# A change to a kernel

A Trainium2 kernel in Tile. Each change is traced through the code before it is run; then its result is given, and at the end why.

## The inputs

From the reference program:

~~~python
D_MODEL = 2048
BATCH = 1
SEQ = 256
DEPTH = 1
HEAD_DIM = 128
A_Q_HEADS = 8
A_KV_HEADS = 2
A_REP = A_Q_HEADS // A_KV_HEADS
WINDOW = 128
BLOCK = 128
B_HEADS = 4
D_FF = 5632
ROPE_THETA = 10000.0
EPS = 1e-6
NEG_INF = -1e30
A_Q = A_Q_HEADS * HEAD_DIM
A_KV = A_KV_HEADS * HEAD_DIM
A_WIDTH = A_Q
B_QK = B_HEADS * 2 * HEAD_DIM
B_V = B_HEADS * 2 * HEAD_DIM
B_WIDTH = B_V
GATE_W = 2 * D_MODEL
W_IN_COLS = A_Q + 2 * A_KV + 2 * B_QK + B_V + GATE_W
SPLITS = tuple(np.cumsum([A_Q, A_KV, A_KV, B_QK, B_QK, B_V, D_MODEL])[:].tolist())
kernel_name = "hybrid_gated_window_gqa_diff_attn_macaron"
_drawn_inputs = setup_inputs
def setup_inputs(seed: int = 0) -> dict:
    key = jax.random.key(seed)
    ks = jax.random.split(key, 24)
    L = DEPTH
    def nrm(k, shape, fan_in):
        return jax.random.normal(k, shape, jnp.float32) * (fan_in ** -0.5)
    def gain(k, dim):
        return 1.0 + 0.05 * jax.random.normal(k, (L, dim), jnp.float32)
    return {
        "x": jax.random.normal(ks[0], (BATCH, SEQ, D_MODEL), jnp.float32),
        "ffn1_pre_g": gain(ks[1], D_MODEL),
        "ffn1_w_gate": nrm(ks[2], (L, D_MODEL, D_FF), D_MODEL),
        "ffn1_w_up": nrm(ks[3], (L, D_MODEL, D_FF), D_MODEL),
        "ffn1_w_down": nrm(ks[4], (L, D_FF, D_MODEL), D_FF),
        "ffn1_post_g": gain(ks[5], D_MODEL),
        "mix_pre_g": gain(ks[6], D_MODEL),
        "w_in": nrm(ks[7], (L, D_MODEL, W_IN_COLS), D_MODEL),
        "gate_bias": 0.01 * jax.random.normal(ks[8], (L, GATE_W), jnp.float32),
        "sink_logit": 0.5 * jax.random.normal(ks[9], (L, A_Q_HEADS), jnp.float32),
        "lambda_q1": 0.1 * jax.random.normal(ks[10], (L, HEAD_DIM), jnp.float32),
        "lambda_k1": 0.1 * jax.random.normal(ks[11], (L, HEAD_DIM), jnp.float32),
        "lambda_q2": 0.1 * jax.random.normal(ks[12], (L, HEAD_DIM), jnp.float32),
        "lambda_k2": 0.1 * jax.random.normal(ks[13], (L, HEAD_DIM), jnp.float32),
        "subln_g": gain(ks[14], 2 * HEAD_DIM),
        "w_proj_a": nrm(ks[15], (L, A_WIDTH, D_MODEL), A_WIDTH),
        "w_proj_b": nrm(ks[16], (L, B_WIDTH, D_MODEL), B_WIDTH),
        "w_out": nrm(ks[17], (L, D_MODEL, D_MODEL), D_MODEL),
        "mix_post_g": gain(ks[18], D_MODEL),
        "ffn2_pre_g": gain(ks[19], D_MODEL),
        "ffn2_w_gate": nrm(ks[20], (L, D_MODEL, D_FF), D_MODEL),
        "ffn2_w_up": nrm(ks[21], (L, D_MODEL, D_FF), D_MODEL),
        "ffn2_w_down": nrm(ks[22], (L, D_FF, D_MODEL), D_FF),
        "ffn2_post_g": gain(ks[23], D_MODEL),
    }
def setup_inputs(seed=0):
    import zlib
    import numpy as np
    out = dict(_drawn_inputs(seed))
    spreads = {}
    factors = {'gate_bias': 8.0, 'sink_logit': 8.0, 'ffn2_post_g': 3.646}
    for name, (base, spread) in spreads.items():
        noise = np.random.default_rng([zlib.crc32(name.encode()), seed]).standard_normal(out[name].shape)
        drawn = base * np.exp(spread * noise) if base else spread * noise
        out[name] = __import__('jax').numpy.asarray(drawn.astype(out[name].dtype))
    for name, factor in factors.items():
        out[name] = (out[name] * factor).astype(out[name].dtype)
    return out
~~~

## The kernel

This version passes the check below. Parts that the changes do not touch are left out, as marked.

~~~python
import math
from contextlib import ExitStack, nullcontext
import numpy as np
import concourse.bass as bass
import concourse.tile as tile
from concourse import mybir
from concourse.masks import make_identity
from concourse._compat import with_exitstack
F32 = mybir.dt.float32
F32R = mybir.dt.float32r
AF = mybir.ActivationFunctionType
ALU = mybir.AluOpType
AX = mybir.AxisListType
P = 128
D = 2048
SEQ = 256
# ... lines 17 to 21 left out
NC = 512
EPS = 1e-6
SCALE = HD ** -0.5
LAM_INIT = 0.8 - 0.6 * math.exp(-0.3 * 0)
NEG = -1e30
OFF_QA, OFF_KV, OFF_QB, OFF_KB, OFF_VB, OFF_GA, OFF_GB = 0, 1024, 1536, 2560, 3584, 4608, 6656
KU = D // (2 * P)
# ... lines 29 to 37 stand in the diff
    ctx: ExitStack,
    tc: tile.TileContext,
    x, ffn1_pre_g, ffn1_w_gate, ffn1_w_up, ffn1_w_down, ffn1_post_g,
    mix_pre_g, w_in, gate_bias, sink_logit, lambda_q1, lambda_k1, lambda_q2,
    lambda_k2, subln_g, w_proj_a, w_proj_b, w_out, mix_post_g,
    ffn2_pre_g, ffn2_w_gate, ffn2_w_up, ffn2_w_down, ffn2_post_g,
    c_rope, c_mask,
    out,
# ... lines 46 to 76 stand in the diff
        return ap.bitcast(F32)
# ... lines 78 to 84 stand in the diff
    ident_r = const.tile([P, P], F32R, name="ident_r")
    sink = const.tile([P, NQ], F32, name="sink")
# ... lines 87 to 89 left out
    gains = t2()[0:16, 0:P]
    nc.scalar.dma_start(gains, ffn1_pre_g[0].rearrange("(k p) -> k p", p=P))
    make_identity(nc, ident)
    warm = t2p.tile([P, NC], mybir.dt.bfloat16, tag="t2", name=nm("warm"))
    nc.vector.memset(warm, 0.0)
    wacc = acc_tile()
    for _ in range(WARM):
# ... lines 97 to 134 stand in the diff
    def mm3(o, lhi, llo, rhi, rlo, first, last):
        nc.tensor.matmul(o, lhi, rhi, start=first, stop=False)
        nc.tensor.matmul(o, llo, rhi, start=False, stop=False)
        nc.tensor.matmul(o, lhi, rlo, start=False, stop=last)
    deferred = []
    ticker = [None]
    def later(fn, n=1):
        deferred.append([n, fn])
    def pump():
        for d in list(deferred):
            d[0] -= 1
            if d[0] <= 0:
                deferred.remove(d)
                d[1]()
        if ticker[0] is not None:
            try:
                next(ticker[0])
            except StopIteration:
                ticker[0] = None
    def drain():
        while deferred or ticker[0] is not None:
            pump()
    def run_block(start, nu, lhs, after, lag=0, pre=None, tail=None):
        acc = [acc_tile(), acc_tile()]
        for i in range(nu + lag):
            if pre is not None:
                if i == 0:
                    pre(0, 0)
                    if not lag:
                        pre(0, 1)
                if i + 1 < nu:
                    pre(i + 1, 0)
                k = i - lag if lag else i + 1
                if 0 <= k < nu:
                    pre(k, 1)
            if tail is not None and i == nu + lag - 1:
                tail(0, 0)
# ... lines 172 to 187 stand in the diff
        nc.vector.tensor_scalar(v, ss, mul, add, ALU.mult, ALU.add)
        r = small(w, tag + "r")
        nc.gpsimd.tensor_tensor(r, v, mhalf.to_broadcast([P, w]) if w > 1 else mhalf, ALU.pow)
        return r
    xT = {}
    upd = {}
    r_pre = [None, None]
    pre_ss = [None, None]
    def make_xT(gi):
        done = set()
        def pre(u, h):
# ... lines 199 to 201 left out
                lo_of.clear()
            done.add((u, h))
# ... lines 204 to 210 stand in the diff
            if h == 0:
                xT[u] = xTp.tile([P, 2, 2, SEQ], F32R, tag="xT", name=nm("xT"))
            t = xT[u][:, :, :, h * P:(h + 1) * P]
            gs = [gT[:, 16 * gi + 2 * u + j:16 * gi + 2 * u + j + 1] for j in range(2)]
            for j in range(2):
                hi_of[h] = nc.scalar.activation(t[:, 0, j, :], tp[:, j, :], AF.Copy, scale=gs[j])
# ... lines 217 to 222 left out
            if u % 2:
                n = u // 2
                def sq():
                    with queued(hi_of[h]):
                        nc.scalar.activation(t2(), x_sb[h][:, n * NC:(n + 1) * NC], AF.Square,
                                             accum_out=pre_ss[h][:, n:n + 1])
                if n == 3:
                    sq()
                else:
                    later(sq, 2)
            if u == KU - 1:
                s1 = small(1, "pn1")
                nc.vector.reduce_sum(s1, pre_ss[h], axis=AX.X)
                r_pre[h] = rsqrt_of(s1, 1.0 / D, EPS, "pn")
# ... lines 237 to 267 stand in the diff
        else:
            src = acc
        if n < 3:
            nc.scalar.activation(t2(), src, AF.Square, accum_out=ss[:, n:n + 1])
            nc.vector.tensor_tensor(fv, src, gb, ALU.mult)
            if n == 2:
                nc.vector.reduce_sum(ss[:, 3:4], ss[:, 0:3], axis=AX.X)
                nc.vector.tensor_scalar(ss[:, 3:4], ss[:, 3:4], mul, add, ALU.mult, ALU.add)
        else:
            s1, v = small(1, "q1"), small(1, "qv")
            if add_prev:
                nc.vector.scalar_tensor_tensor(t2(), src, 1.0, src, ALU.mult, ALU.mult, accum_out=s1)
            else:
                nc.scalar.activation(t2(), src, AF.Square, accum_out=s1)
            nc.vector.scalar_tensor_tensor(v, s1, mul, ss[:, 3:4], ALU.mult, ALU.add)
            pw = small(1, "qr")
            pi = nc.gpsimd.tensor_tensor(pw, v, mhalf, ALU.pow)
            if add_prev:
                with queued(pi):
                    nc.gpsimd.tensor_tensor(fv, src, gb, ALU.mult)
# ... lines 288 to 366 stand in the diff
    def constants():
        gains2 = t2()[0:34, 0:P]
# ... lines 369 to 372 left out
        mask_f = t2()[:, 0:256].rearrange("p (a b) -> p a b", b=P)
# ... lines 374 to 389 left out
        def gains_T():
            gtp = tp_tile()
# ... lines 392 to 402 stand in the diff
        nc.vector.tensor_scalar_mul(t, t, r_pre[h])
        roper[h] = t
    def rope_apply(acc, h, nh):
        w = nh * HD
        a, b = t2(), t2()
        av = acc[:, 0:w].rearrange("p (n d) -> p n d", d=HD)
        bv = b[:, 0:w].rearrange("p (n d) -> p n d", d=HD)
        tb = roper[h]
        nc.vector.tensor_tensor(a[:, 0:w].rearrange("p (n d) -> p n d", d=HD), av,
                                tb[:, 0:HD].unsqueeze(1).to_broadcast([P, nh, HD]), ALU.mult)
        for q in range(2):
            o = slice(q * 64, q * 64 + 64)
            i = slice(64 - q * 64, 128 - q * 64)
            nc.vector.tensor_tensor(bv[:, :, o], av[:, :, i],
                                    tb[:, HD + q * 64:HD + q * 64 + 64].unsqueeze(1).to_broadcast([P, nh, 64]), ALU.mult)
        nc.vector.tensor_tensor(a[:, 0:w], a[:, 0:w], b[:, 0:w], ALU.add)
        return a
    def split_v(acc, t, h):
        nc.scalar.activation(t[0], acc, AF.Copy, scale=r_pre[h])
# ... lines 422 to 470 stand in the diff
            self.s, self.h, self.hh = s, h, hh
# ... lines 472 to 481 stand in the diff
            e = t2()
            for c in range(2):
                nc.scalar.activation(e[:, c * 256:c * 256 + 256], sc[:, c, :], AF.Exp, bias=nm_[:, c:c + 1],
                                     scale=SCALE, accum_out=rs[:, c:c + 1])
            nc.vector.reciprocal(rc, rs)
            nc.vector.tensor_mul(rc[:, 1:2], rc[:, 1:2], nlam)
            nc.vector.tensor_scalar_mul(e[:, 256:512], e[:, 256:512], rc[:, 1:2])
# ... lines 489 to 500 stand in the diff
            ss = small(1, "bss")
            nc.scalar.activation(o[:, 256:512], pv, AF.Square, accum_out=ss)
            r = rsqrt_of(ss, 1.0 / 256, EPS, "b")
            nc.vector.tensor_scalar_mul(o[:, 0:256], pv, r)
# ... lines 505 to 514 stand in the diff
                g = gT[:, 48 + j:49 + j]
                nc.scalar.activation(t[:, 0, 2 * hh + j, :], tp[:, j, :], AF.Copy, scale=g)
                nc.vector.scalar_tensor_tensor(t[:, 1, 2 * hh + j, :], tp[:, j, :], g, f32(t[:, 0, 2 * hh + j, :]),
                                               ALU.mult, ALU.subtract)
    class ItemA:
        def __init__(self, h, p):
            self.h, self.p = h, p
        def s0(self):
# ... lines 523 to 529 stand in the diff
                mm3(sc[:, i, :], q[:, 0, qi, :], q[:, 1, qi, :], kva["k"][:, 0, g, :], kva["k"][:, 1, g, :], True, False)
                nc.tensor.matmul(sc[:, i, mb * P:(mb + 1) * P], ident_r, mask_r[:, h, :], start=False, stop=True)
            mx, nm_, rs, rc, d = (small(2, t) for t in ("mx", "nm", "rs", "rc", "d"))
            hs = slice(2 * p, 2 * p + 2)
            nc.vector.reduce_max(mx, sc, axis=AX.X)
            nc.vector.scalar_tensor_tensor(nm_, mx, -SCALE, nsink[:, hs], ALU.mult, ALU.min)
            nc.vector.tensor_tensor(d, nm_, sink[:, hs], ALU.add)
            e = t2()
            for i in range(2):
                nc.scalar.activation(e[:, i * 256:i * 256 + 256], sc[:, i, :], AF.Exp, bias=nm_[:, i:i + 1],
                                     scale=SCALE, accum_out=rs[:, i:i + 1])
            es = small(2, "es")
            nc.scalar.activation(es, d, AF.Exp)
            nc.vector.tensor_tensor(rs, rs, es, ALU.add)
            nc.vector.reciprocal(rc, rs)
            for i in range(2):
# ... lines 546 to 559 stand in the diff
            pv = at_tile()[:, 0, :]
# ... lines 561 to 571 stand in the diff
        def s3(self):
            pass
    def pipeline(items, offs):
        n = len(items)
        for t in range(n + offs[-1]):
            for st, o in enumerate(offs):
# ... lines 578 to 630 stand in the diff
def _constants():
    inv = np.float32(10000.0) ** (-np.arange(0, HD, 2, dtype=np.float32) / np.float32(HD))
    ang = np.arange(SEQ, dtype=np.float32)[:, None] * inv[None, :].astype(np.float32)
# ... lines 634 to 639 left out
def kernel(**inputs):
# ... lines 641 to 646 left out
    for name, a in named:
        a = np.ascontiguousarray(a)
        arrays[f"in_{name}"] = a
        args.append(nc.dram_tensor(f"in_{name}", a.shape, mybir.dt.from_np(a.dtype), kind="ExternalInput").ap())
    args.append(nc.dram_tensor("out_0", (1, SEQ, D), F32, kind="ExternalOutput").ap())
# ... lines 652 to 655 left out
~~~

## The check

Each version is built for the chip and then run in the instruction-level simulator with its race detector on. The run must end, and the outputs must be finite and agree with the reference within bounds. A version can fail by a data race, a semaphore race, a deadlock, NaN or inf, wrong values, a read of memory that it has not written, or a refusal by the build. The simulator fills memory that was never written with NaN and refuses most reads of bytes that still belong to an earlier tile. Tile gives a tile its slot at its first write; tiles of one tag take their slots in the order in which the code first writes them, while other ready work may be reordered; a deadlock over slots is found when the kernel is built.

## Change 1, to the kernel above

~~~diff
--- before.py
+++ after.py
@@ -29,9 +29,9 @@
 LAG = 2
 LAG_END = 3
 LA = 2
-SP0, SP1 = 3, 3
-PACE0 = 5
+NS = 2
 AHEAD = 2
+PARTS = ((0, 3), (3, 7), (7, 11))
 WARM = 7
 @with_exitstack
 def encoder_layer(
@@ -46,31 +46,33 @@
 ):
     nc = tc.nc
     const = ctx.enter_context(tc.tile_pool(name="const", bufs=1))
-    xpool = ctx.enter_context(tc.tile_pool(name="xpool", bufs=1))
-    rawp = ctx.enter_context(tc.tile_pool(name="rawp", bufs=4))
-    wp = ctx.enter_context(tc.tile_pool(name="wp", bufs=10))
-    g4p = ctx.enter_context(tc.tile_pool(name="g4p", bufs=20))
+    rawp = ctx.enter_context(tc.tile_pool(name="rawp", bufs=3))
+    wp = ctx.enter_context(tc.tile_pool(name="wp", bufs=6))
+    bigp = ctx.enter_context(tc.tile_pool(name="bigp", bufs=10))
     xTp = ctx.enter_context(tc.tile_pool(name="xTp", bufs=KU))
-    t2p = ctx.enter_context(tc.tile_pool(name="t2p", bufs=6))
-    bcp = ctx.enter_context(tc.tile_pool(name="bcp", bufs=2))
+    t2p = ctx.enter_context(tc.tile_pool(name="t2p", bufs=8))
     sm = ctx.enter_context(tc.tile_pool(name="sm", bufs=4))
-    accp = ctx.enter_context(tc.tile_pool(name="accp", bufs=4, space=bass.MemoryType.PSUM))
-    tpp = ctx.enter_context(tc.tile_pool(name="tpp", bufs=2, space=bass.MemoryType.PSUM))
-    atp = ctx.enter_context(tc.tile_pool(name="atp", bufs=2, space=bass.MemoryType.PSUM))
+    accp = ctx.enter_context(tc.tile_pool(name="accp", bufs=7, space=bass.MemoryType.PSUM))
+    tpp = ctx.enter_context(tc.tile_pool(name="tpp", bufs=1, space=bass.MemoryType.PSUM))
+    drp = ctx.enter_context(tc.tile_pool(name="drp", bufs=1, space=bass.MemoryType.DRAM))
     uid = [0]
     def nm(s):
         uid[0] += 1
         return f"{s}_{uid[0]}"
     def acc_tile():
         return accp.tile([P, NC], F32, tag="acc", name=nm("acc"))
-    def tp_tile():
+    flip = [0]
+    def tp_tile(alt=False):
+        flip[0] ^= 1
+        if alt and flip[0]:
+            return accp.tile([P, 4, P], F32, tag="acc", name=nm("tpa"))
         return tpp.tile([P, 4, P], F32, tag="tp", name=nm("tp"))
     def at_tile():
-        return atp.tile([P, 2, 256], F32, tag="at", name=nm("at"))
-    def t2():
-        return t2p.tile([P, NC], F32, tag="t2", name=nm("t2"))
-    def g4(shape, dt=F32R):
-        return g4p.tile([P] + shape, dt, tag="g4", name=nm("g4"))
+        return accp.tile([P, 2, 256], F32, tag="acc", name=nm("at"))
+    def t2(dt=F32):
+        return t2p.tile([P, NC], dt, tag="t2", name=nm("t2"))
+    def big(shape, dt=F32R):
+        return bigp.tile([P] + shape, dt, tag="big", name=nm("big"))
     def small(w, tag):
         return sm.tile([P, w], F32, tag=tag, name=nm(tag))
     def f32(ap):
@@ -78,7 +80,8 @@
     x_in = x[0]
     out_v = out[0]
     ident = const.tile([P, P], F32, name="ident")
-    x_sb = [xpool.tile([P, D], F32, name=f"x_sb{h}") for h in range(2)]
+    x_sb = [None, None]
+    x_dram = [drp.tile([P, D], F32, name=f"x_dram{h}") for h in range(2)]
     gT = const.tile([P, 50], F32, name="gT")
     rope = const.tile([P, 2, 256], F32, name="rope")
     mask_r = const.tile([P, 2, P], F32R, name="mask_r")
@@ -97,38 +100,68 @@
         nc.tensor.matmul(wacc, warm[:, 0:P], warm, start=True, stop=True)
     nc.gpsimd.memset(mhalf, -0.5)
     units = []
-    def add_block(w, r0, nu, c0):
+    def add_units(w, r0, rows, c0, kinds):
         start = len(units)
-        for u in range(nu):
-            units.append(w[r0 + 256 * u:r0 + 256 * u + 256, c0:c0 + NC])
+        r = r0
+        for k in kinds:
+            n, c = (512, NC) if k == "T" else (256, 2 * NC)
+            units.append((k, w[r:r + n, c0:c0 + c]))
+            r += n
+        assert r == r0 + rows
         return start
+    def add_tall(w, r0, rows, c0):
+        return add_units(w, r0, rows, c0, "T" * (rows // 512))
+    def add_wide(w, r0, rows, c0, ns=0):
+        return add_units(w, r0, rows, c0, "S" * ns + "N" * (rows // 256 - ns)), "S" * ns + "N" * (rows // 256 - ns)
     loaded, emitted = {}, {}
     spill, paced = set(), set()
     lo_of, hi_of = {}, {}
     def queued(ins):
         return nullcontext() if ins is None else tc.issue_after(ins.ins)
+    def load_unit(k, js=None):
+        kind, src = units[k]
+        if k not in loaded:
+            loaded[k] = rawp.tile([P, 4, NC], F32, tag="raw", name=nm("raw"))
+        raw = loaded[k]
+        if kind == "T":
+            src = src.rearrange("(j p) c -> p j c", p=P)
+            for j in js if js is not None else (slice(0, 4),):
+                nc.sync.dma_start(raw[:, j, :], src[:, j, :])
+        elif kind == "N":
+            nc.sync.dma_start(raw.rearrange("p (j c) w -> p j (c w)", c=2),
+                              src.rearrange("(j p) c -> p j c", p=P))
+        else:
+            v = raw.rearrange("p (c j) w -> p j c w", j=2)
+            for j in range(2):
+                nc.sync.dma_start(v[:, 1 - j], src[j * P:(j + 1) * P, :].rearrange("p (c w) -> p c w", c=2))
     def load_upto(i):
         for k in range(len(loaded), min(i + 1, len(units))):
-            loaded[k] = rawp.tile([P, 2, NC], F32, tag="raw", name=nm("raw"))
-            c = units[k].shape[1]
-            dst = loaded[k].rearrange("p a b -> p (a b)").rearrange("p (j c) -> p j c", c=c)
-            src = units[k].rearrange("(j p) c -> p j c", p=P)
-            for j in range(2) if k == 0 else (slice(None),):
-                nc.sync.dma_start(dst[:, j], src[:, j])
+            load_unit(k)
     def emit_upto(i):
         for k in range(len(emitted), min(i + 1, len(units))):
             load_upto(k)
-            raw = loaded[k]
-            if k in spill:
-                hi, lo = g4([2, NC]), g4([2, NC])
-            else:
-                hi = wp.tile([P, 2, NC], F32R, tag="w", name=nm("whi"))
-                lo = wp.tile([P, 2, NC], F32R, tag="w", name=nm("wlo"))
-            for j in range(2) if k == 0 else (slice(0, 2),):
-                nc.scalar.copy(hi[:, j], raw[:, j])
+            raw, kind = loaded[k], units[k][0]
+            def pair(pool=None):
+                if pool is None:
+                    return [wp.tile([P, 4, NC], F32R, tag="w", name=nm("w")) for _ in range(2)]
+                return [big([4, NC]), big([4, NC])]
+            def split(hi, lo, sl):
+                nc.scalar.copy(hi[:, sl], raw[:, sl])
                 with queued(lo_of.get(0) if k in paced else None):
-                    nc.vector.tensor_tensor(lo[:, j], raw[:, j], f32(hi[:, j]), ALU.subtract)
-            emitted[k] = (hi, lo)
+                    nc.vector.tensor_tensor(lo[:, sl], raw[:, sl], f32(hi[:, sl]), ALU.subtract)
+            hi, lo = pair("big" if k in spill else None)
+            if kind != "S":
+                for j in [slice(i, i + 1) for i in range(4)] if k == 0 else [slice(0, 4)]:
+                    split(hi, lo, j)
+                emitted[k] = (hi, lo)
+                continue
+            split(hi, lo, slice(0, 3))
+            nc.vector.tensor_tensor(raw[:, 1::2], raw[:, 1:3], raw[:, 3:4].to_broadcast([P, 2, NC]), ALU.add)
+            nc.vector.tensor_tensor(raw[:, 2], raw[:, 2], raw[:, 1], ALU.add)
+            nc.vector.tensor_tensor(raw[:, 0], raw[:, 0], raw[:, 2], ALU.add)
+            thi, tlo = pair("big")
+            split(thi, tlo, slice(0, 4))
+            emitted[k] = (hi, lo, thi, tlo)
     def weights(k):
         emit_upto(k + LA)
         return emitted[k]
@@ -172,16 +205,62 @@
             for h, u in ((0, i), (1, i - lag)):
                 if not 0 <= u < nu:
                     continue
-                whi, wlo = weights(start + u)
+                whi, wlo = weights(start + u // 2)
                 t = lhs(u, h)
                 for j in range(2):
-                    mm3(acc[h], t[:, 0, j, :], t[:, 1, j, :], whi[:, j, :], wlo[:, j, :],
+                    q = 2 * (u % 2) + j
+                    mm3(acc[h], t[:, 0, j, :], t[:, 1, j, :], whi[:, q, :], wlo[:, q, :],
                         u == 0 and j == 0, u == nu - 1 and j == 1)
                 if u == nu - 1:
-                    after(h, acc[h])
+                    after(h, 0, acc[h])
+            if i % 2:
+                pump()
+    def mm3s(o, t, w, q, first, last):
+        mm3(o, t[0], t[1], w[0][:, q, :], w[1][:, q, :], first, last)
+    def run_wide(block, lhs, forms, after):
+        start, kinds = block
+        ns = kinds.count("S")
+        bank = {}
+        for u, kind in enumerate(kinds):
+            w = weights(start + u)
+            if kind == "S":
+                t = lhs(u, 0), lhs(u, 1)
+                a11, a12, a22 = [(t[h][:, 0, j, :], t[h][:, 1, j, :]) for h, j in ((0, 0), (0, 1), (1, 1))]
+                fm = forms(u)
+                s1, s2, s3, s4 = [(fm[:, 0, i, :], fm[:, 1, i, :]) for i in range(4)]
+                ops = {"P1": (a11, w[0:2], 1), "P2": (a12, w[0:2], 0), "P3": (s4, w[0:2], 2),
+                       "Q5": (s1, w[2:4], 1), "P7": (s3, w[2:4], 3), "P6": (s2, w[2:4], 2), "Q4": (a22, w[2:4], 0)}
+                order = ("P1", "P2", "P6", "Q5", "P3", "P7", "Q4") if u == ns - 1 else \
+                    ("P1", "P2", "P3", "Q5", "P7", "P6", "Q4")
+                for o in order:
+                    if u == 0:
+                        bank[o] = acc_tile()
+                    mm3s(bank[o], *ops[o], u == 0, u == ns - 1)
+                if u == ns - 1:
+                    a, u2, v = t2(), t2(), t2()
+                    nc.scalar.copy(a, bank["P1"])
+                    nc.vector.tensor_tensor(bank["P2"], bank["P2"], a, ALU.add)
+                    nc.vector.tensor_tensor(u2, bank["P6"], a, ALU.add)
+                    nc.vector.tensor_tensor(v, bank["Q5"], u2, ALU.subtract)
+                    nc.vector.tensor_tensor(bank["P3"], bank["P3"], v, ALU.add)
+                    nc.vector.tensor_tensor(u2, bank["P7"], u2, ALU.add)
+                    nc.vector.tensor_tensor(bank["P1"], bank["Q5"], u2, ALU.subtract)
+                    nc.vector.tensor_tensor(bank["Q4"], bank["Q4"], u2, ALU.add)
+            else:
+                if u == 0:
+                    bank.update(zip(("P2", "P3", "P1", "Q4"), [acc_tile() for _ in range(4)]))
+                order = (("P2", 0, 0), ("P3", 0, 1), ("P1", 1, 1), ("Q4", 1, 0)) if ns else \
+                    (("P2", 0, 0), ("P3", 0, 1), ("Q4", 1, 0), ("P1", 1, 1))
+                for o, h, c in order:
+                    t = lhs(u, h)
+                    for j in range(2):
+                        mm3s(bank[o], (t[:, 0, j, :], t[:, 1, j, :]), w, 2 * j + c,
+                             u == 0 and j == 0, u == len(kinds) - 1 and j == 1)
+                    if u == len(kinds) - 1:
+                        after(h, c, bank[o])
             pump()
-    def quad(t, u):
-        return t[:, :, 2 * (u % 2):2 * (u % 2) + 2, :]
+    def half_of(t, u, h):
+        return t[:, :, 2 * (u % 2):2 * (u % 2) + 2, h * P:(h + 1) * P]
     def rsqrt_of(ss, mul, add, tag):
         w = ss.shape[-1]
         v = small(w, tag + "v")
@@ -204,7 +283,7 @@
             if h in upd:
                 with queued(lo_of.get((u - AHEAD, h))):
                     upd[h](u)
-            tp = tp_tile()
+            tp = tp_tile(True)
             for j in range(2):
                 k = 2 * u + j
                 nc.tensor.transpose(tp[:, j, :], x_sb[h][:, k * P:(k + 1) * P], ident)
@@ -237,31 +316,56 @@
         return pre
     def lhs_x(u, h):
         return xT[u][:, :, :, h * P:(h + 1) * P]
-    def split_T(src, n, name_shape):
-        tp = tp_tile()
+    def lhs_of(d, off=0):
+        return lambda u, h: half_of(d[(off + u) // 2], off + u, h)
+    xS = {}
+    def make_forms(ns):
+        for u in range(ns):
+            if u % 2 == 0:
+                fb = big([2, 2, 4, P])
+            xf, sf = t2().rearrange("p (j t) -> p j t", j=2), t2().rearrange("p (f t) -> p f t", f=4)
+            nc.vector.tensor_tensor(xf, f32(xT[u][:, 0]), f32(xT[u][:, 1]), ALU.add)
+            a11, a12, a21, a22 = xf[:, 0, 0:P], xf[:, 1, 0:P], xf[:, 0, P:2 * P], xf[:, 1, P:2 * P]
+            nc.vector.tensor_tensor(sf[:, 0], a21, a22, ALU.subtract)
+            nc.vector.tensor_tensor(sf[:, 1], sf[:, 0], a11, ALU.subtract)
+            nc.vector.tensor_tensor(sf[:, 2], a11, a21, ALU.subtract)
+            nc.vector.tensor_tensor(sf[:, 3], sf[:, 1], a12, ALU.add)
+            xS[u] = fb[:, u % 2]
+            nc.scalar.copy(xS[u][:, 0], sf)
+            nc.vector.tensor_tensor(xS[u][:, 1], sf, f32(xS[u][:, 0]), ALU.subtract)
+    def split_T(src, n, hi, lo, alt=False):
+        tp = tp_tile(alt)
         for j in range(n):
             nc.tensor.transpose(tp[:, j, :], src[:, j * P:(j + 1) * P], ident)
-        t = g4(name_shape)
-        nc.scalar.copy(t[:, 0, :, :], tp[:, 0:n, :])
-        nc.vector.tensor_tensor(t[:, 1, :, :], tp[:, 0:n, :], f32(t[:, 0, :, :]), ALU.subtract)
-        return t
+        nc.scalar.copy(hi, tp[:, 0:n, :])
+        nc.vector.tensor_tensor(lo, tp[:, 0:n, :], f32(hi), ALU.subtract)
+    def split_T4(src, t, h, alt=False):
+        split_T(src, 4, t[:, 0, :, h * P:(h + 1) * P], t[:, 1, :, h * P:(h + 1) * P], alt)
     def load_bc(src):
-        t = bcp.tile([P, NC], F32, tag="bc", name=nm("bc"))
+        t = t2()
         nc.sync.dma_start(t, src.partition_broadcast(P))
         return t
     def post_norm(f, r, h, final):
         def add_cols(c0, w):
             nc.vector.scalar_tensor_tensor(
-                x_sb[h][:, c0:c0 + w], f[h][c0 // (2 * NC)][:, c0 % (2 * NC):c0 % (2 * NC) + w],
-                r, x_sb[h][:, c0:c0 + w], ALU.mult, ALU.add)
+                x_sb[h][:, c0:c0 + w], f[h][:, c0:c0 + w], r, x_sb[h][:, c0:c0 + w], ALU.mult, ALU.add)
         if final:
             for c0, w in ((0, NC), (NC, NC), (2 * NC, NC), (3 * NC, NC // 2), (3 * NC + NC // 2, NC // 2)):
                 add_cols(c0, w)
                 nc.sync.dma_start(out_v[h * P:(h + 1) * P, c0:c0 + w], x_sb[h][:, c0:c0 + w])
         else:
-            upd[h] = lambda u: add_cols(u * 256, 256)
+            def step(u):
+                add_cols(u * 256, 256)
+                if u % 4 == 3:
+                    c = slice((u - 3) * 256, (u + 1) * 256)
+                    nc.gpsimd.dma_start(x_dram[h][:, c], x_sb[h][:, c])
+            upd[h] = step
+    def reload_x(src):
+        for h in range(2):
+            x_sb[h] = big([D], F32)
+            nc.gpsimd.dma_start(x_sb[h], src[h])
     def finish_f(acc, f, gb, ss, h, n, add_prev, mul, add, final):
-        fv = f[h][n // 2][:, (n % 2) * NC:(n % 2) * NC + NC]
+        fv = f[h][:, n * NC:(n + 1) * NC]
         if add_prev:
             nc.vector.tensor_tensor(fv, acc, fv, ALU.add)
             src = fv
@@ -288,79 +392,108 @@
             else:
                 nc.vector.tensor_tensor(fv, src, gb, ALU.mult)
             post_norm(f, pw, h, final)
-    def ffn(post_g, pre, plan, lag, final, tail):
+    def ffn(post_g, pre, plan, lag, final, tail, x_src):
         hT = {}
-        f = [[g4([2 * NC], F32) for _ in range(2)] for _ in range(2)]
+        f = [None, None]
         ss = [small(4, f"fss{h}") for h in range(2)]
-        def lhs_h(off):
-            return lambda u, h: quad(hT[(off + u) // 2, h], off + u)
-        for half, (c_lo, c_hi) in enumerate(((0, 6), (6, 11))):
+        def gate_up(c0, run_gate, run_up):
+            s = {}
+            def gate_after(h, c, acc):
+                s[h, c] = t2()
+                nc.scalar.activation(s[h, c], acc, AF.Silu, scale=r_pre[h])
+            def up_after(h, c, acc):
+                hh = t2()
+                nc.vector.scalar_tensor_tensor(hh, acc, r_pre[h], s[h, c], ALU.mult, ALU.mult)
+                def tr():
+                    if c0 + c not in hT:
+                        hT[c0 + c] = big([2, 4, SEQ])
+                    split_T4(hh, hT[c0 + c], h)
+                later(tr, 1)
+            run_gate(gate_after)
+            run_up(up_after)
+        for part, (c_lo, c_hi) in enumerate(PARTS):
             for c in range(c_lo, c_hi):
-                s = [None, None]
-                def gate_after(h, acc, s=s):
-                    s[h] = t2()
-                    nc.scalar.activation(s[h], acc, AF.Silu, scale=r_pre[h])
-                def up_after(h, acc, s=s, c=c):
-                    hh = t2()
-                    nc.vector.scalar_tensor_tensor(hh, acc, r_pre[h], s[h], ALU.mult, ALU.mult)
-                    def tr():
-                        hT[c, h] = split_T(hh, 4, [2, 4, P])
-                    later(tr, 1)
-                run_block(plan["gate"][c], KU, lhs_x, gate_after, lag if c == 0 else 0, pre if c == 0 else None)
-                run_block(plan["up"][c], KU, lhs_x, up_after)
-            nu = 2 * (c_hi - c_lo)
-            for n in range(4):
-                gb = load_bc(post_g[0, n * NC:(n + 1) * NC]) if half == 1 else None
-                last = half == 1 and n == 3
-                def down_after(h, acc, n=n, gb=gb, last=last, half=half):
-                    if half == 0:
-                        nc.scalar.copy(f[h][n // 2][:, (n % 2) * NC:(n % 2) * NC + NC], acc)
-                        return
-                    finish_f(acc, f, gb, ss[h], h, n, True, 4.0 / D, 4.0 * EPS, final)
-                run_block(plan["down"][half][n], nu, lhs_h(2 * c_lo), down_after, (LAG_END if final else LAG) if last else 0,
-                          tail=tail if last else None)
+                if c == 0:
+                    gate_up(0, lambda a: run_block(plan["gate"][0], KU, lhs_x, a, lag, pre),
+                            lambda a: run_block(plan["up"][0], KU, lhs_x, a))
+                    make_forms(NS)
+                elif c % 2:
+                    gate_up(c, lambda a: run_wide(plan["gate"][c], lhs_x, xS.get, a),
+                            lambda a: run_wide(plan["up"][c], lhs_x, xS.get, a))
+            xlast = part == len(PARTS) - 1
+            def down_after(h, c, acc, n, gb):
+                if part == 0:
+                    if f[h] is None:
+                        f[h] = big([D], F32)
+                    nc.scalar.copy(f[h][:, (n + c) * NC:(n + c + 1) * NC], acc)
+                elif not xlast:
+                    fv = f[h][:, (n + c) * NC:(n + c + 1) * NC]
+                    nc.vector.tensor_tensor(fv, acc, fv, ALU.add)
+                else:
+                    finish_f(acc, f, gb[c], ss[h], h, n + c, True, 4.0 / D, 4.0 * EPS, final)
+            lhs = lhs_of(hT, 2 * c_lo)
+            for n in (0, 2):
+                if xlast and n == 2:
+                    reload_x(x_src)
+                    for i in range(2):
+                        gb = [load_bc(post_g[0, (n + i) * NC:(n + i + 1) * NC])]
+                        run_block(plan["down"][part, n + i], 2 * (c_hi - c_lo), lhs,
+                                  lambda h, c, acc, i=i, gb=gb: down_after(h, c, acc, 2 + i, gb),
+                                  (LAG_END if final else LAG) if i else 0, tail=tail if i else None)
+                else:
+                    gb = [load_bc(post_g[0, i * NC:(i + 1) * NC]) for i in range(2)] if xlast else None
+                    run_wide(plan["down"][part, n], lhs, None, lambda h, c, acc: down_after(h, c, acc, n, gb))
     def plan_ffn(w_gate, w_up, w_down):
-        pl = {"gate": {}, "up": {}, "down": [[], []]}
-        for half, (c_lo, c_hi) in enumerate(((0, 6), (6, 11))):
+        pl = {"gate": {}, "up": {}, "down": {}}
+        for part, (c_lo, c_hi) in enumerate(PARTS):
             for c in range(c_lo, c_hi):
-                pl["gate"][c] = add_block(w_gate[0], 0, KU, c * NC)
-                pl["up"][c] = add_block(w_up[0], 0, KU, c * NC)
-            for n in range(4):
-                pl["down"][half].append(add_block(w_down[0], c_lo * NC, 2 * (c_hi - c_lo), n * NC))
+                if c == 0:
+                    pl["gate"][0] = add_tall(w_gate[0], 0, D, 0)
+                    pl["up"][0] = add_tall(w_up[0], 0, D, 0)
+                elif c % 2:
+                    pl["gate"][c] = add_wide(w_gate[0], 0, D, c * NC, NS)
+                    pl["up"][c] = add_wide(w_up[0], 0, D, c * NC, NS)
+            r0, rows = c_lo * NC, (c_hi - c_lo) * NC
+            pl["down"][part, 0] = add_wide(w_down[0], r0, rows, 0)
+            if part < len(PARTS) - 1:
+                pl["down"][part, 2] = add_wide(w_down[0], r0, rows, 2 * NC)
+            else:
+                for n in (2, 3):
+                    pl["down"][part, n] = add_tall(w_down[0], r0, rows, n * NC)
         return pl
     wi = w_in[0]
     plan1 = plan_ffn(ffn1_w_gate, ffn1_w_up, ffn1_w_down)
     pm = {}
-    for s in range(2):
-        pm["kb", s] = add_block(wi, 0, KU, OFF_KB + s * NC)
-        pm["qb", s] = add_block(wi, 0, KU, OFF_QB + s * NC)
-        pm["vb", s] = add_block(wi, 0, KU, OFF_VB + s * NC)
-    pm["kv"] = add_block(wi, 0, KU, OFF_KV)
-    for s in range(2):
-        pm["qa", s] = add_block(wi, 0, KU, OFF_QA + s * NC)
-    for n in range(4):
-        pm["ga", n] = add_block(wi, 0, KU, OFF_GA + n * NC)
-        pm["gb", n] = add_block(wi, 0, KU, OFF_GB + n * NC)
-        pm["pb", n] = add_block(w_proj_b[0], 0, 4, n * NC)
-        pm["pa", n] = add_block(w_proj_a[0], 0, 4, n * NC)
-    for n in range(4):
-        pm["wo", n] = add_block(w_out[0], 0, KU, n * NC)
+    pm["kv"] = add_tall(wi, 0, D, OFF_KV)
+    for key, off in (("kb", OFF_KB), ("qb", OFF_QB), ("vb", OFF_VB), ("ga0", OFF_GA), ("qa", OFF_QA),
+                     ("gb0", OFF_GB), ("ga2", OFF_GA + 2 * NC)):
+        pm[key] = add_wide(wi, 0, D, off)
+    for n in (0, 2):
+        if n:
+            pm["gb2"] = add_wide(wi, 0, D, OFF_GB + 2 * NC)
+        pm["pb", n] = add_wide(w_proj_b[0], 0, 1024, n * NC)
+        pm["pa", n] = add_wide(w_proj_a[0], 0, 1024, n * NC)
+    pm["wo", 0] = add_wide(w_out[0], 0, D, 0)
+    for n in (2, 3):
+        pm["wo", n] = add_tall(w_out[0], 0, D, n * NC)
     plan2 = plan_ffn(ffn2_w_gate, ffn2_w_up, ffn2_w_down)
-    for b in (pm["kb", 0], plan2["gate"][0]):
-        spill.update(range(b - SP0, b + SP1))
-        paced.update(range(b + PACE0, b + KU))
-    spill.update((len(units) - 3, len(units) - 2))
+    for b in (pm["kv"], plan2["gate"][0]):
+        spill.add(b)
+        paced.add(b + 3)
     def load_x(h, c0, c1):
         nc.sync.dma_start(x_sb[h][:, c0:c1], x_in[h * P:(h + 1) * P, c0:c1])
+    for h in range(2):
+        x_sb[h] = big([D], F32)
     load_x(0, 0, 256)
-    load_upto(0)
+    load_unit(0, (0, 1))
     load_x(1, 0, 256)
+    load_unit(0, (2, 3))
     for h in range(2):
         load_x(h, 256, 1024)
     load_upto(1)
     for h in range(2):
         load_x(h, 1024, 2048)
-    load_upto(3)
+    load_upto(2)
     gtp = tp_tile()
     nc.tensor.transpose(gtp[:, 0, 0:16], gains, ident[0:16, 0:16])
     nc.vector.tensor_copy(gT[:, 0:16], gtp[:, 0, 0:16])
@@ -392,11 +525,11 @@
             nc.tensor.transpose(gtp[:, 0, 0:34], gains2, ident[0:34, 0:34])
             nc.vector.tensor_copy(gT[:, 16:50], gtp[:, 0, 0:34])
             nc.vector.tensor_scalar_mul(gT[:, 48:50], gT[:, 48:50], 1.0 - LAM_INIT)
-        later(gains_T, 8)
-    later(constants, 8)
+        later(gains_T, 4)
+    later(constants, 4)
     pres = [make_xT(i) for i in range(3)]
     pres[0](0, 0)
-    ffn(ffn1_post_g, pres[0], plan1, 0, False, pres[1])
+    ffn(ffn1_post_g, pres[0], plan1, 0, False, pres[1], [x_in[h * P:(h + 1) * P, :] for h in range(2)])
     roper = {}
     def rope_tables(h):
         t = rope[:, h, :]
@@ -422,49 +555,36 @@
         nc.vector.scalar_tensor_tensor(t[1], acc, r_pre[h], f32(t[0]), ALU.mult, ALU.subtract)
     kbT, qbT, vb, qaT, oaT, obT = {}, {}, {}, {}, {}, {}
     kva = {}
-    def k_after(s):
-        def after(h, acc):
-            if h == 0:
-                for i in range(2):
-                    kbT[s, i] = g4([2, 2, 256])
-            if h not in roper:
-                rope_tables(h)
+    def k_after(h, c, acc):
+        a = rope_apply(acc, h, 4)
+        def tr():
+            if c not in kbT:
+                kbT[c] = big([2, 4, SEQ])
+            split_T4(a, kbT[c], h, True)
+        later(tr, 1)
+    def q_after(dst):
+        def after(h, c, acc):
             a = rope_apply(acc, h, 4)
             def tr():
-                tp = tp_tile()
-                for j in range(4):
-                    nc.tensor.transpose(tp[:, j, :], a[:, j * P:(j + 1) * P], ident)
-                for i in range(2):
-                    o = kbT[s, i][:, :, :, h * P:(h + 1) * P]
-                    nc.scalar.copy(o[:, 0], tp[:, 2 * i:2 * i + 2, :])
-                    nc.vector.tensor_tensor(o[:, 1], tp[:, 2 * i:2 * i + 2, :], f32(o[:, 0]), ALU.subtract)
+                if c not in dst:
+                    dst[c] = big([2, 4, SEQ])
+                split_T4(a, dst[c], h, True)
             later(tr, 1)
         return after
-    def q_after(dst, s):
-        def after(h, acc):
-            a = rope_apply(acc, h, 4)
-            def tr():
-                dst[s, h] = split_T(a, 4, [2, 4, P])
-            later(tr, 1)
-        return after
-    def v_after(s):
-        def after(h, acc):
-            vb[s, h] = g4([2, NC])
-            split_v(acc, (vb[s, h][:, 0, :], vb[s, h][:, 1, :]), h)
-        return after
-    def kv_after(h, acc):
+    def v_after(h, c, acc):
+        if c not in vb:
+            vb[c] = big([2, 2, NC])
+        split_v(acc, (vb[c][:, h, 0, :], vb[c][:, h, 1, :]), h)
+    def kv_after(h, c, acc):
         if h == 0:
-            kva["k"] = g4([2, 2, 256])
-            kva["v"] = g4([2, 2, 256])
+            t = big([2, 2, 2, 256])
+            kva["k"], kva["v"] = t[:, 0], t[:, 1]
+        rope_tables(h)
         split_v(acc[:, 256:512], (kva["v"][:, 0, h, :], kva["v"][:, 1, h, :]), h)
         a = rope_apply(acc, h, 2)
         def tr():
-            tp = tp_tile()
-            for j in range(2):
-                nc.tensor.transpose(tp[:, j, :], a[:, j * P:(j + 1) * P], ident)
             o = kva["k"][:, :, :, h * P:(h + 1) * P]
-            nc.scalar.copy(o[:, 0], tp[:, 0:2, :])
-            nc.vector.tensor_tensor(o[:, 1], tp[:, 0:2, :], f32(o[:, 0]), ALU.subtract)
+            split_T(a, 2, o[:, 0], o[:, 1], True)
         later(tr, 1)
     class ItemB:
         def __init__(self, s, h, hh):
@@ -472,10 +592,10 @@
         def s0(self):
             s, h, hh = self.s, self.h, self.hh
             sc = at_tile()
-            q, k = qbT[s, h], kbT[s, hh]
+            q, k = qbT[s][:, :, :, h * P:(h + 1) * P], kbT[s]
             for c in range(2):
                 ci = 2 * hh + c
-                mm3(sc[:, c, :], q[:, 0, ci, :], q[:, 1, ci, :], k[:, 0, c, :], k[:, 1, c, :], True, True)
+                mm3(sc[:, c, :], q[:, 0, ci, :], q[:, 1, ci, :], k[:, 0, ci, :], k[:, 1, ci, :], True, True)
             mx, nm_, rs, rc = (small(2, t) for t in ("mx", "nm", "rs", "rc"))
             nc.vector.reduce_max(mx, sc, axis=AX.X)
             nc.vector.tensor_scalar_mul(nm_, mx, -SCALE)
@@ -489,12 +609,13 @@
             nc.vector.scalar_tensor_tensor(e[:, 0:256], e[:, 0:256], rc[:, 0:1], e[:, 256:512], ALU.mult, ALU.add)
             self.e = e
         def s1(self):
-            self.aT = split_T(self.e, 2, [2, 2, P])
+            self.aT = t2(F32R).rearrange("p (a b c) -> p a b c", a=2, b=2)
+            split_T(self.e, 2, self.aT[:, 0], self.aT[:, 1], True)
         def s2(self):
             s, h, hh = self.s, self.h, self.hh
             pv = at_tile()[:, 0, :]
             for kt in range(2):
-                v = vb[s, kt]
+                v = vb[s][:, kt]
                 mm3(pv, self.aT[:, 0, kt, :], self.aT[:, 1, kt, :], v[:, 0, hh * 256:hh * 256 + 256],
                     v[:, 1, hh * 256:hh * 256 + 256], kt == 0, kt == 1)
             o = t2()
@@ -505,10 +626,10 @@
             self.o = o
         def s3(self):
             s, h, hh = self.s, self.h, self.hh
-            if hh == 0:
-                obT[s, h] = g4([2, 4, P])
-            t = obT[s, h]
-            tp = tp_tile()
+            if s not in obT:
+                obT[s] = big([2, 4, SEQ])
+            t = obT[s][:, :, :, h * P:(h + 1) * P]
+            tp = tp_tile(True)
             for j in range(2):
                 nc.tensor.transpose(tp[:, j, :], self.o[:, j * P:(j + 1) * P], ident)
             for j in range(2):
@@ -523,7 +644,7 @@
             h, p = self.h, self.p
             g = p // 2
             sc = at_tile()
-            q = qaT[g, h]
+            q = qaT[g][:, :, :, h * P:(h + 1) * P]
             mb = 1 - h
             for i in range(2):
                 qi = (2 * p + i) % 4
@@ -546,14 +667,13 @@
                 nc.vector.tensor_scalar_mul(e[:, i * 256:i * 256 + 256], e[:, i * 256:i * 256 + 256], rc[:, i:i + 1])
             self.e = e
         def s1(self):
-            tp = tp_tile()
+            tp = tp_tile(True)
             for kt in range(2):
                 for i in range(2):
                     nc.tensor.transpose(tp[:, 2 * kt + i, :], self.e[:, i * 256 + kt * P:i * 256 + kt * P + P], ident)
-            t = g4([2, 4, P])
-            nc.scalar.copy(t[:, 0], tp)
-            nc.vector.tensor_tensor(t[:, 1], tp, f32(t[:, 0]), ALU.subtract)
-            self.pT = t
+            self.pT = [t2(F32R).rearrange("p (a b) -> p a b", b=P) for _ in range(2)]
+            nc.scalar.copy(self.pT[0], tp)
+            nc.vector.tensor_tensor(self.pT[1], tp, f32(self.pT[0]), ALU.subtract)
         def s2(self):
             h, p = self.h, self.p
             g = p // 2
@@ -561,11 +681,11 @@
             v = kva["v"]
             for kt in range(2):
                 mm3(pv, v[:, 0, kt, g * P:(g + 1) * P], v[:, 1, kt, g * P:(g + 1) * P],
-                    self.pT[:, 0, 2 * kt:2 * kt + 2, :], self.pT[:, 1, 2 * kt:2 * kt + 2, :], kt == 0, kt == 1)
-            if p % 2 == 0:
-                oaT[g, h] = g4([2, 4, P])
+                    self.pT[0][:, 2 * kt:2 * kt + 2, :], self.pT[1][:, 2 * kt:2 * kt + 2, :], kt == 0, kt == 1)
+            if g not in oaT:
+                oaT[g] = big([2, 4, SEQ])
             j = 2 * (p % 2)
-            t = oaT[g, h]
+            t = oaT[g][:, :, :, h * P:(h + 1) * P]
             pvv = pv.rearrange("p (i q) -> p i q", q=P)
             nc.scalar.copy(t[:, 0, j:j + 2, :], pvv)
             nc.vector.tensor_tensor(t[:, 1, j:j + 2, :], pvv, f32(t[:, 0, j:j + 2, :]), ALU.subtract)
@@ -578,53 +698,64 @@
                 if 0 <= t - o < n:
                     getattr(items[t - o], f"s{st}")()
             yield
-    offs = (0, 2, 4, 6)
-    for s in range(2):
-        run_block(pm["kb", s], KU, lhs_x, k_after(s), LAG if s == 0 else 0, pres[1] if s == 0 else None)
-        run_block(pm["qb", s], KU, lhs_x, q_after(qbT, s))
-        run_block(pm["vb", s], KU, lhs_x, v_after(s))
-        drain()
-        ticker[0] = pipeline([ItemB(s, h, hh) for h in range(2) for hh in range(2)], offs)
-    run_block(pm["kv"], KU, lhs_x, kv_after)
-    for s in range(2):
-        run_block(pm["qa", s], KU, lhs_x, q_after(qaT, s))
+    run_block(pm["kv"], KU, lhs_x, kv_after, LAG, pres[1])
+    run_wide(pm["kb"], lhs_x, None, k_after)
+    run_wide(pm["qb"], lhs_x, None, q_after(qbT))
+    run_wide(pm["vb"], lhs_x, None, v_after)
     drain()
-    ticker[0] = pipeline([ItemA(h, p) for h in range(2) for p in range(4)], (0, 2, 4))
+    ticker[0] = pipeline([ItemB(s, h, hh) for s in range(2) for h in range(2) for hh in range(2)], (0, 1, 2, 3))
+    gates = {}
+    def gate_block(key, off, n):
+        bb = [load_bc(gate_bias[0, off + (n + i) * NC:off + (n + i + 1) * NC]) for i in range(2)]
+        def after(h, c, acc):
+            t = t2()
+            nc.vector.scalar_tensor_tensor(t, acc, r_pre[h], bb[c], ALU.mult, ALU.add)
+            if key not in gates:
+                gates[key] = big([2, 2, NC], F32)
+            nc.scalar.activation(gates[key][:, c, h, :], t, AF.Sigmoid)
+        run_wide(pm[f"{key}{n}"], lhs_x, None, after)
     mT = {}
-    for n in range(4):
-        gates = {}
-        for key, off in (("ga", 0), ("gb", D)):
-            bb = load_bc(gate_bias[0, off + n * NC:off + (n + 1) * NC])
-            def g_after(h, acc, key=key, bb=bb):
-                t = t2()
-                nc.vector.scalar_tensor_tensor(t, acc, r_pre[h], bb, ALU.mult, ALU.add)
-                if h == 0:
-                    gates[key] = g4([2, NC], F32)
-                nc.scalar.activation(gates[key][:, h, :], t, AF.Sigmoid)
-            run_block(pm[key, n], KU, lhs_x, g_after)
-        if n == 0:
-            drain()
-        mb_ = [None, None]
-        def pb_after(h, acc):
-            nc.vector.tensor_tensor(gates["gb"][:, h, :], acc, gates["gb"][:, h, :], ALU.mult)
-        def pa_after(h, acc, n=n):
+    def merge(n):
+        ga, gb = gates.pop("ga"), gates.pop("gb")
+        def pb_after(h, c, acc):
+            nc.vector.tensor_tensor(gb[:, c, h, :], acc, gb[:, c, h, :], ALU.mult)
+        def pa_after(h, c, acc):
             m = t2()
-            nc.vector.tensor_tensor(m, acc, gates["ga"][:, h, :], ALU.mult)
-            nc.vector.tensor_tensor(m, m, gates["gb"][:, h, :], ALU.add)
+            nc.vector.tensor_tensor(m, acc, ga[:, c, h, :], ALU.mult)
+            nc.vector.tensor_tensor(m, m, gb[:, c, h, :], ALU.add)
             def tr():
-                mT[n, h] = split_T(m, 4, [2, 4, P])
+                if n + c not in mT:
+                    mT[n + c] = big([2, 4, SEQ])
+                split_T4(m, mT[n + c], h, True)
             later(tr, 1)
-        run_block(pm["pb", n], 4, lambda u, h: quad(obT[u // 2, h], u), pb_after)
-        run_block(pm["pa", n], 4, lambda u, h: quad(oaT[u // 2, h], u), pa_after)
-    f = [[g4([2 * NC], F32) for _ in range(2)] for _ in range(2)]
+        run_wide(pm["pb", n], lhs_of(obT), None, pb_after)
+        run_wide(pm["pa", n], lhs_of(oaT), None, pa_after)
+    gate_block("ga", 0, 0)
+    run_wide(pm["qa"], lhs_x, None, q_after(qaT))
+    drain()
+    ticker[0] = pipeline([ItemA(h, p) for h in range(2) for p in range(4)], (0, 1, 2))
+    gate_block("gb", D, 0)
+    ga0, gb0 = gates.pop("ga"), gates.pop("gb")
+    gate_block("ga", 0, 2)
+    drain()
+    ga2 = gates.pop("ga")
+    gates.update(ga=ga0, gb=gb0)
+    merge(0)
+    gates["ga"] = ga2
+    gate_block("gb", D, 2)
+    merge(2)
+    f = [big([D], F32) for _ in range(2)]
     ss = [small(4, f"fss{h}") for h in range(2)]
-    for n in range(4):
-        gb = load_bc(mix_post_g[0, n * NC:(n + 1) * NC])
-        def o_after(h, acc, n=n, gb=gb):
-            finish_f(acc, f, gb, ss[h], h, n, False, 1.0 / D, EPS, False)
-        run_block(pm["wo", n], KU, lambda u, h: quad(mT[u // 2, h], u), o_after, LAG if n == 3 else 0,
-                  tail=pres[2] if n == 3 else None)
-    ffn(ffn2_post_g, pres[2], plan2, LAG, True, None)
+    def o_after(h, c, acc, n, gb):
+        finish_f(acc, f, gb[c], ss[h], h, n + c, False, 1.0 / D, EPS, False)
+    gb = [load_bc(mix_post_g[0, n * NC:(n + 1) * NC]) for n in range(2)]
+    run_wide(pm["wo", 0], lhs_of(mT), None, lambda h, c, acc: o_after(h, c, acc, 0, gb))
+    reload_x(x_dram)
+    for n in (2, 3):
+        gbn = [load_bc(mix_post_g[0, n * NC:(n + 1) * NC])]
+        run_block(pm["wo", n], KU, lhs_of(mT), lambda h, c, acc, n=n, gbn=gbn: o_after(h, c, acc, n, gbn),
+                  LAG if n == 3 else 0, tail=pres[2] if n == 3 else None)
+    ffn(ffn2_post_g, pres[2], plan2, LAG, True, None, x_dram)
 _INS = ['x', 'ffn1_pre_g', 'ffn1_w_gate', 'ffn1_w_up', 'ffn1_w_down', 'ffn1_post_g', 'mix_pre_g', 'w_in', 'gate_bias',
         'sink_logit', 'lambda_q1', 'lambda_k1', 'lambda_q2', 'lambda_k2', 'subln_g', 'w_proj_a', 'w_proj_b', 'w_out',
         'mix_post_g', 'ffn2_pre_g', 'ffn2_w_gate', 'ffn2_w_up', 'ffn2_w_down', 'ffn2_post_g']
~~~

### Trace

1. The diff in order:
   - Constants: `NS`, `PARTS` in; `SP0`, `SP1`, `PACE0` out.
   - Pools: raw 3, w 6, big 10, t2 8, acc 7 banks, tp 1 bank, a DRAM pool; `xpool`, `bcp`, `atp` go. `tp_tile(alt)` may take an acc bank.
   - `x_sb` becomes big tiles, with `x_dram` behind them.
   - Units become kinds T, N, S; `load_unit` and `emit_upto` are rewritten.
   - `run_block` takes two row pairs per unit and pumps only under `if i % 2:`. `run_wide` is new.
   - `make_xT` uses `tp_tile(True)`; `make_forms`, `split_T`, `post_norm`, `reload_x` are new or altered.
   - The ffn, its plan, spill/paced sets and first loads are rewritten; `later(constants, 4)` replaces 8.
   - After-functions, attention items, gates and merge move to big tiles.

2. Space. Old large pools: x 16384, raw 16384, w 40960, g4 81920, xT 32768, t2 12288, bc 4096, sum 204800. New: raw 24576, w 49152, big 81920, xT 32768, t2 16384, sum 204800. const and sm gain no printed tag, so the total is unchanged. PSUM is 7 + 1 = 8 banks.

3. Unit layouts. N puts row block j, column half c at index 2j+c; `run_wide` reads `2 * j + c`. T puts four row blocks in order; `q = 2 * (u % 2) + j` matches. S writes `v[:, 1 - j]`, index 2c+1-j: raw0=B21, raw1=B11, raw2=B22, raw3=B12. After the three adds: raw1=B11+B12, raw3=B12+B22, raw2=B11+B12+B22, raw0=all four. The first add overlaps its inputs, but each element of raw3 is read by both rows before row two overwrites it.

4. Do the seven products give the four results? s1=A21-A22, s2=s1-A11, s3=A11-A21, s4=s2+A12. P1+P2=C11. Q5-P6 = -A21B22+A22B22+A11(B11+B12+B22); minus P1 plus P3 leaves A11B12+A12B22=C12. P1+P6+P7 = A21B11-A22(B11+B12+B22); Q5 minus that is A21B12+A22B22=C22; Q4 plus that is A21B11+A22B21=C21. Bank names in the N order agree: P2 (0,0), P3 (0,1), P1 (1,1), Q4 (1,0).

5. PSUM operands. Each VectorE combination has one bank input and one t2 input, so the one-PSUM-input rule holds. VectorE then writes P1, P2, P3, Q4, and the N matmuls follow with `start` False. The Trainium skill's PSUM page says VectorE writes leave the written bits alone; all 512 columns were set by the earlier products, so the matmuls accumulate onto the combined values. Closed as far as the written bits go.

6. Big slots, ten. Part 0 down: hT 3, f 2, forms 1, then up to four S tiles, at most 10. Parts 1 and 2 during gate/up: f 2, forms 1, S 4, earlier hT 2, sum 9. Last down: f 2, hT 4, x 2, spilled kv unit 2, sum 10. Mix: kva, kb 2, qb 2, vb 2, obT[0], ga sum 9; obT[1] comes at the eighth tick, after kb[0], qb[0] and vb[0] are finished. Output block: mT 4, f 2, x 2, spill 2, sum 10. No cycle.

7. w slots, six. In a lagged block at i=4, unit 4 is emitted while unit 1 is still to be read by h=1 at i=4 and 5. That write must wait, but those matmuls use units 1 and 2 only, and other ready work may pass. It costs time, with no cycle.

8. t2 slots, eight. ItemA peaks at e twice, pT four, plus two bias tiles: 8. ItemB peaks at 5+2=7. An S combination in an up block holds four gates and three temporaries: 7. These close.

9. The pump rate. Formerly `run_block` ended every trip with `pump()`; now only odd i pumps (the other `pump()` in that hunk belongs to `run_wide`). Who counts in pumps? `later(constants, 4)` was halved. `later(tr, 1)` after trip 7 runs at trip 7's pump. In `make_xT`, however, `later(sq, 2)` is unchanged. Is every `sq` traced before `nc.vector.reduce_sum(s1, pre_ss[h], axis=AX.X)` at u=7?

10. Run by hand for ffn1 gate 0, lag 0, h=0:
    - i=0: `pre(1, 0)` queues sq n=0, count 2. Trip 1 pump gives 1, trip 3 pump runs it.
    - i=2: `pre(3, 0)` queues n=1; trip 3 gives 1, trip 5 runs it.
    - i=4: `pre(5, 0)` queues n=2, count 2. Trip 4 has no pump. Trip 5 gives 1.
    - i=6: `pre(7, 0)` runs n=3 at once through `if n == 3: sq()`, then traces `reduce_sum` over all of `pre_ss[h]`. n=2 is still queued.
    - i=7: pump runs n=2, writing `pre_ss[h][:, 2:3]` after the reduction.

    With the old pump, n=2 ran at the end of i=5, before i=6. Now the read of column 2 precedes its only printed write.

11. Could something else pump between? `weights` and `emit_upto` do not; `drain` comes far later. h=1 with lag 0 follows the same trips. In the lagged blocks, h=1 queues n=2 at i=7; pump 7 gives 1, and `pre(7, 1)` at i=9 precedes pump 9. All three norms are hit.

12. Could Tile reorder the late square ahead? It tracks the pair as a write after a read, so the reduction stays first. The allocation of `pre_ss` is among left-out lines; a clearing there would leave a sum short of a quarter of the row, but no printed line writes column 2 earlier. In the first norm the slot is fresh, so the bytes were never written and hold the NaN fill. `rsqrt_of` would carry it to `r_pre`, then to `Silu`.

13. `x_dram` round trip. `step` stores columns 0:1024 at u=3 and 1024:2048 at u=7; `reload_x(x_dram)` comes after, and Tile orders the DRAM tile. The first ffn reloads from `x_in`, which was not updated. Closed.

14. Weighing. Layouts, algebra and slots close. The certain fault is the halved pump rate with `later(sq, 2)` left alone: the first RMS reduction reads a column of `pre_ss` not yet written, on every schedule. The forecast is a read of unwritten memory, which may instead surface as NaN.

Verdict before the run: it reads memory that it has not written, or goes out of bounds (chance of passing: 4 in 100).

### Result

The version read memory that it had not written, or went out of bounds.

~~~text
RuntimeError: Attempt to read data for sbuf tensor pns0_12_140 (id: 23) accessed memory that's partially uninitialized
~~~

## Why change 1 failed

Another version passed the same check. Against the failing version:

~~~diff
--- before.py
+++ after.py
@@ -215,8 +215,10 @@
                     after(h, 0, acc[h])
             if i % 2:
                 pump()
-    def mm3s(o, t, w, q, first, last):
-        mm3(o, t[0], t[1], w[0][:, q, :], w[1][:, q, :], first, last)
+    def mm3s(o, t, w, q, first, last, skip=False):
+        nc.tensor.matmul(o, t[0], w[0][:, q, :], start=first, stop=False, skip_group_check=skip)
+        nc.tensor.matmul(o, t[1], w[0][:, q, :], start=False, stop=False, skip_group_check=skip)
+        nc.tensor.matmul(o, t[0], w[1][:, q, :], start=False, stop=last, skip_group_check=skip)
     def run_wide(block, lhs, forms, after):
         start, kinds = block
         ns = kinds.count("S")
@@ -255,7 +257,7 @@
                     t = lhs(u, h)
                     for j in range(2):
                         mm3s(bank[o], (t[:, 0, j, :], t[:, 1, j, :]), w, 2 * j + c,
-                             u == 0 and j == 0, u == len(kinds) - 1 and j == 1)
+                             u == 0 and j == 0, u == len(kinds) - 1 and j == 1, ns > 0)
                     if u == len(kinds) - 1:
                         after(h, c, bank[o])
             pump()
@@ -308,7 +310,7 @@
                 if n == 3:
                     sq()
                 else:
-                    later(sq, 2)
+                    later(sq, 1)
             if u == KU - 1:
                 s1 = small(1, "pn1")
                 nc.vector.reduce_sum(s1, pre_ss[h], axis=AX.X)
~~~

The tensor in the message is likely the h=0 sum-of-squares tile `pre_ss[0]`; the line that creates it is not printed. `run_block` now pumps only under `if i % 2:`, while the squares are still queued with `later(sq, 2)`.

In the first norm, `pre(5, 0)` queues column 2 at i=4. The pump at i=5 lowers its count to 1. At i=6, `pre(7, 0)` writes column 3 directly and then emits `nc.vector.reduce_sum(s1, pre_ss[h], axis=AX.X)` over all four columns. Column 2 is written only by the pump at i=7. Columns 0, 1 and 3 were written by then, which fits "partially uninitialized".

The old per-trip pump protected the same lines: counts fell at i=4 and i=5, so the square was traced before i=6. `later(sq, 1)` restores this, since the i=5 pump then runs it. In a lagged block, h=1 queues it at i=7 and that trip's pump runs it before i=9. This is a cure.

The deciding rule is the checker's refusal to read unwritten bytes, together with the code's emission order. A chip would be harmed too (not run): the code orders the reduction before the square, so the row statistic would include whatever the slot held.

The trace in hindsight. The forecast was right. Steps 9 to 11 decided it, and their trip counts recount correctly: columns 0 and 1 run at trips 3 and 5, column 2 only at trip 7. Step 12 left open a clearing among left-out lines and a possible NaN; the message settles both, as the read itself was refused. Step 6 omits the boundary from part 1 to part 2: four hT, two f, one forms and four S tiles make 11 against 10 slots. The first hT is finished early in the last down block, and the passing version shows that no deadlock follows. Step 5 argued only from the written bits and did not ask about the simulator's group check.

To carry over. When a change alters how often a deferred-work queue is pumped, recount every queued delay against the first reader of its result, in lagged blocks too, and not only the delays the change rescaled.
